# Gated linear attention layer, latent attention layer and final normalisation

A Trainium2 kernel in raw Bass, and a series of changes to it. Each change is traced through the code, then its result is given.

SP streams weight units into the four slots of `w_raw`; ACT writes a rounded copy to `w_hi`, DVE writes the remainder to `w_lo`, and PE multiplies both parts into eight PSUM banks. The counters `raw_ready`, `hi_ready`, `lo_ready` and `unit_done` carry each unit from SP through ACT and DVE to PE and back to the ring. The first layer runs eight steps of 24 units, each with level-wise decayed scores, followed by the `w_o` projection; the second layer runs eight steps of 16 units, followed by the `w_out` projection. The input `x` arrives in column groups of `h`, is turned by PE transposes and is split in the same way as the weights. Every order between engines comes from an explicit semaphore wait, and banks 2 and 3 are used in turn by several stages.

## The inputs

The reference program's inputs, by name, type and shape:

~~~text
x: float32 [1, 256, 2048]
norm_g: float32 [2, 2048]
hg_w_in: float32 [1, 2048, 12288]
hg_g_norm: float32 [1, 256]
hg_w_out: float32 [1, 4096, 2048]
hg_lb: float32 [2, 2048]
kv_in_norm_g: float32 [2048]
w_kv_down: float32 [2048, 576]
kv_norm_g: float32 [512]
w_kv_up: float32 [512, 8192]
mla_w_in: float32 [1, 2048, 4864]
mla_q_norm_g: float32 [1, 768]
mla_w_q_up: float32 [1, 768, 6144]
mla_w_out: float32 [1, 4096, 2048]
final_norm_g: float32 [2048]
~~~

## The kernel

This version passes the check below. Parts that the changes do not touch are left out, as marked.

~~~python
import concourse.bass as bass
from concourse import mybir
from contextlib import ExitStack
TOKENS = 256
TILES = TOKENS // 128
D_MODEL = 2048
D_INNER = 4096
KEY_DIM = 128
HG_HEADS = 16
HG_VAL = 256
Q_LORA = 768
KV_LORA = 512
NOPE = 128
ROPE = 64
V_DIM = 128
EPS = 1e-6
ATT_SCALE = float(NOPE + ROPE) ** -0.5
MASKED = -1e30
SMALLEST_F = 1e-19
KT = D_MODEL // 128
KT_INNER = D_INNER // 128
KT_Q = Q_LORA // 128
KT_C = KV_LORA // 128
UNIT = 1024
UNIT_Q = 1152
RING = 4
AHEAD = 3
STEPS = 8
A_UNITS = 24
B_UNITS = 16
GROUPS = D_MODEL // 512
O_UNITS = KT_INNER // 2
KV_UNITS = 8
CQ_UNITS = 12
ROPE_UNITS = 2
C_UNITS = KV_UNITS + CQ_UNITS + ROPE_UNITS
# ... lines 37 to 41 left out
UNITS = OUT0 + GROUPS * O_UNITS
LEVELS = 8
LEVELS_AT = 9
SCORES_AT = (18, 19)
OUT_AT = 22
CONST_COLS = 128 + 128 + 256 + 256 + 384
LEVEL_COLS = (LEVELS - 1) * 128
MASK_COLS = LEVEL_COLS + 2 * 128
PAIR = 2 * TOKENS
GAIN_COLS = 3 * KT + KT_C + KT_Q + 2 + 2 * HG_HEADS
def build(nc, w_a, w_o, w_c, w_bkv, w_bq, w_bg, w_out, x, consts, masks, gains, final_g, out, h_store):
    fp32 = mybir.dt.float32
    f32r = mybir.dt.float32r
    ALU = mybir.AluOpType
    ACT = mybir.ActivationFunctionType
    AX = mybir.AxisListType
    ds = bass.ds
    ctx = ExitStack()
    with ctx:
        def sb(name, shape, dt=fp32, stack=ctx):
            return stack.enter_context(nc.sbuf_tensor(name, shape, dt))
        def sem(name):
            return ctx.enter_context(nc.semaphore(name))
# ... lines 65 to 107 left out
        levels_mem = ExitStack()
        level_scores = sb("level_scores", [128, LEVEL_COLS], stack=levels_mem)
        levels_mem.close()
        att_lo = sb("att_lo", [128, 2, TILES, 128], f32r, stack=a_mem)
        cross_lo = sb("cross_lo", [128, 2, 128], f32r, stack=a_mem)
        sb("levels_rest", [128, LEVEL_COLS - (2 * TILES + 2) * 128], stack=a_mem)
        both_tiles = sb("both_tiles", [128, 2, 128], stack=a_mem)
        att = ranges[:, 0:512].rearrange("p (e t n) -> p e t n", e=2, t=TILES)
        cross_own = sb("cross_own", [128, 2 * 128 + 2 * TILES], stack=a_mem)
        cross_whole = cross_own[:, 0:256].rearrange("p (e n) -> p e n", e=2)
        own = cross_own[:, 256:256 + 2 * TILES]
        att_hi = sb("att_hi", [128, 2, TILES, 128], f32r, stack=a_mem)
        cross_hi = sb("cross_hi", [128, 2, 128], f32r, stack=a_mem)
        val_hi = sb("val_hi", [128, TILES, 512], f32r, stack=a_mem)
        val_lo = sb("val_lo", [128, TILES, 512], f32r, stack=a_mem)
        gate = sb("gate", [128, TILES, 512], stack=a_mem)
        a_mem.close()
        b_mem = ExitStack()
        cT_hi = sb("cT_hi", [128, KT_C, TOKENS], f32r, stack=b_mem)
        cT_lo = sb("cT_lo", [128, KT_C, TOKENS], f32r, stack=b_mem)
        cqT_hi = sb("cqT_hi", [128, KT_Q, TOKENS], f32r, stack=b_mem)
        cqT_lo = sb("cqT_lo", [128, KT_Q, TOKENS], f32r, stack=b_mem)
        k_nope = sb("k_nope", [128, 4, TOKENS], stack=b_mem)
# ... lines 131 to 146 left out
        f_mem = ExitStack()
        h_fin = sb("h_fin", [128, TILES, D_MODEL], stack=f_mem)
        final_sb = sb("final_sb", [128, D_MODEL], stack=f_mem)
        f_mem.close()
        ps = ctx.enter_context(nc.psum_tensor("ps", [128, 8 * 512], fp32))
        def bank(b, n=1):
            return ps[:, b * 512:(b + n) * 512]
        raw_ready = [sem(f"raw_ready{i}") for i in range(RING)]
        x_ready = [sem(f"x_ready{g}") for g in range(GROUPS)]
        x_first = sem("x_first")
        ident_ready = sem("ident_ready")
        gain_ready = sem("gain_ready")
        const_ready = sem("const_ready")
        x_again = [sem(f"x_again{g}") for g in range(GROUPS)]
        h_stored = sem("h_stored")
        h_back = [sem(f"h_back{g}") for g in range(GROUPS)]
        gain_back = sem("gain_back")
        out_stored = sem("out_stored")
        hi_ready = sem("hi_ready")
# ... lines 166 to 254 left out
        def slot(base, n):
            return (base + n) % RING
        def known(v):
            return isinstance(v, int)
        def lo_part(dve, dst, src, gain, high):
            return dve.scalar_tensor_tensor(out=dst, in0=src, scalar=gain, in1=high.bitcast(fp32),
                                            op0=ALU.mult, op1=ALU.subtract)
        def b_cols(n):
            return UNIT_Q if 4 <= n % B_UNITS < 8 else UNIT
        def half(ap, level, i):
            return ap.rearrange("p e (b i m) -> p e b i m", i=2, m=1 << level)[:, :, :, i, :]
        def q_side(mem, head=slice(0, 2)):
            return mem[:, :].rearrange("p (c e r n) -> p r e c n", c=2, e=2, r=2)[:, 1, head]
        def tile_side(mem, tile, side):
            return mem[:, :].rearrange("p (c e r n) -> p c r e n", c=2, e=2, r=2)[:, tile if side else 1 - tile, side]
        def tokens_half(tile, side, level):
            return half(tile_side(ranges, tile, side), level, side ^ tile)
        def last_token(ap, tile):
            m = ap.shape[-1]
            return ap[:, :, :, 0:1] if tile else ap[:, :, :, m - 1:m]
        def places(level, mem):
            dst = qk_dec[:, level].rearrange("p e r n -> p (e r) n")
            src = mem[:, :].rearrange("p (c x n) -> p c x n", c=2, n=128)
            if level == LEVELS - 1:
                return [(dst, src[:, 1])]
            return [(half(dst, level, 1 - c), half(src[:, c], level, 1 - c)) for c in range(2)]
        def unit_gains(unit):
# ... lines 282 to 290 left out
            elif B0 <= unit < OUT0 and (unit - B0) % B_UNITS >= 8:
                gain, rows, kt = g_mla, 2, 2 * ((unit - B0) % B_UNITS - 8)
            else:
                return None
            width = UNIT // rows
            return [(gain[:, kt + e:kt + e + 1], slice(e * width, (e + 1) * width)) for e in range(rows)]
        def unit_number(base, i, per, n):
            return base + i * per + n if known(i) else base + n
        def x_bank(pair):
            return 2 + pair % 6
        @block.sync
        def _(sp):
            x_rows = x.rearrange("(t p) n -> p t n", p=128)
            def load_x(g, done, cols=slice(0, 512)):
                cols = slice(g * 512 + cols.start, g * 512 + cols.stop)
                sp.dma_start(h[:, :, cols], x_rows[:, :, cols]).then_inc(done, 16)
            def load(unit, s, src, cols):
                if not known(unit) or unit >= RING:
                    sp.wait_ge(lo_ready, unit - (RING - 1))
                sp.dma_start(w_raw[:, s, 0:cols], src).then_inc(raw_ready[s], 16)
            sp.dma_start(ident, consts[:, 0:128]).then_inc(ident_ready, 16)
            load_x(0, x_first, slice(0, 256))
            load(0, 0, w_a[0], UNIT)
            sp.dma_start(gain_sb[:, :], gains).then_inc(gain_ready, 16)
            load_x(0, x_ready[0], slice(256, 512))
            for n in range(1, GROUPS):
                load_x(n, x_ready[n])
                load(n, n, w_a[n], UNIT)
            for n in range(RING, 2 * RING):
                load(n, n - RING, w_a[n], UNIT)
            sp.dma_start(const_sb[:, 128:], consts[:, 128:]).then_inc(const_ready, 16)
            sp.dma_start(mask_sb[:, :], masks).then_inc(const_ready, 16)
            with sp.Fori(2, STEPS * A_UNITS // RING) as i:
                for n in range(RING):
                    load(i * RING + n, n, w_a[i * RING + n], UNIT)
            for n in range(RING):
                load(WO0 + n, slot(WO0, n), w_o[n], UNIT)
            sp.wait_ge(cross_done, STEPS)
            def store_stream(g):
                sp.wait_ge(h_ready, TILES * (g + 1))
                cols = slice(g * 512, (g + 1) * 512)
                sp.dma_start(h_store.rearrange("(t p) n -> p t n", p=128)[:, :, cols], h[:, :, cols]).then_inc(h_stored, 16)
            for i in range(1, GROUPS * O_UNITS // RING):
                if i >= 6 and (i - 6) % 4 == 0:
                    store_stream((i - 6) // 4)
                if i <= GROUPS:
                    load_x(i - 1, x_again[i - 1])
                for n in range(RING):
                    load(WO0 + i * RING + n, n, w_o[i * RING + n], UNIT)
# ... lines 340 to 347 left out
            for n in range(2 * RING):
                load(OUT0 + n, slot(OUT0, n), w_out[n], UNIT)
            sp.wait_ge(yb_lo, STEPS)
            sp.wait_ge(h_stored, 16 * GROUPS)
            for i in range(2, GROUPS * O_UNITS // RING):
                if i < 2 + GROUPS:
                    cols = slice((i - 2) * 512, (i - 1) * 512)
                    sp.dma_start(h_fin[:, :, cols], h_store.rearrange("(t p) n -> p t n", p=128)[:, :, cols]).then_inc(h_back[i - 2], 16)
                if i == 2 + GROUPS:
                    sp.dma_start(final_sb[:, :], final_g.partition_broadcast(128)).then_inc(gain_back, 16)
                for n in range(RING):
                    load(OUT0 + i * RING + n, slot(OUT0, n), w_out[i * RING + n], UNIT)
            for part in range(TILES * GROUPS):
                tile, g = divmod(part, GROUPS)
                cols = slice(g * 512, (g + 1) * 512)
                sp.wait_ge(fin_scaled, part + 1)
                sp.dma_start(out[0, tile * 128:(tile + 1) * 128, cols], h_fin[:, tile, cols]).then_inc(out_stored, 16)
            sp.wait_ge(out_stored, TILES * GROUPS * 16)
        @block.gpsimd
        def _(pool):
            pool.memset(minus_half[:, :], -0.5).then_inc(half_ready, 1)
            pool.wait_ge(half_ready, 1)
            def rsqrt(dst, n, done):
                pool.tensor_tensor(dst[:, 0:n], ms[:, 0:n], minus_half[:, 0:n], ALU.pow).then_inc(done, 1)
# ... lines 372 to 408 left out
        def _(act):
            def split_hi(base, i, per, n, cols=UNIT):
                s = slot(base, n)
                turn = (base + n - s) // RING + 1
                act.wait_ge(raw_ready[s], i * (per // RING * 16) + 16 * turn)
                if not known(i) or base + i * per + n >= RING:
                    act.wait_ge(unit_done, i * per + (base + n - RING + 1))
                for gain, at in unit_gains(unit_number(base, i, per, n)) or [(1.0, slice(0, cols))]:
                    last = act.activation(w_hi[:, s, at], w_raw[:, s, at], ACT.Copy, scale=gain)
                last.then_inc(hi_ready, 1)
            def mean(n, src, width, done):
                act.activation(ms[:, 0:n], src, ACT.Copy, scale=1.0 / width, bias=EPS).then_inc(done, 1)
            def c_mean(src, square, done):
                for t in range(TILES):
                    act.activation(ms[:, t:t + 1], src[:, t:t + 1], ACT.Copy, scale=r_h2[:, square, t:t + 1],
                                   bias=EPS).then_inc(done, 1)
            def x_hi(pair):
                act.wait_ge(turned, pair + 1)
                for e in range(2):
                    kt = 2 * pair + e
                    act.activation(nT_hi[:, kt, :], bank(x_bank(pair))[:, e * TOKENS:(e + 1) * TOKENS], ACT.Copy,
                                   scale=g_hg[:, kt:kt + 1]).then_inc(n_hi, 1)
            def x_squares(g):
                if g == 0:
                    act.wait_ge(x_first, 16)
                act.wait_ge(x_ready[g], 16)
                for t in range(TILES):
                    if g:
                        act.wait_ge(sq_done, TILES * g + t - 1)
                    act.activation((kq, level_scores)[t][:, 0:512], h[:, t, g * 512:(g + 1) * 512], ACT.Square,
                                   accum_out=sums[:, 8 + 4 * t + g:9 + 4 * t + g]).then_inc(sq_done, 1)
            split_hi(A0, 0, A_UNITS, 0)
            act.wait_ge(gain_ready, 16)
            x_hi(0)
            x_hi(1)
            for n in range(1, AHEAD):
                split_hi(A0, 0, A_UNITS, n)
            def y_out(jp):
                def gate_sigmoid():
                    act.wait_ge(unit_done, jp * A_UNITS + A_UNITS)
                    for t in range(TILES):
                        last = act.activation(gate[:, t, :], bank(4 + t), ACT.Sigmoid, scale=r_x[:, t:t + 1])
                    last.then_inc(gsig_ready, 1)
                def turned_hi():
                    act.wait_ge(yturn_done, jp + 1)
                    for c in range(4):
                        last = act.activation(aT_hi[:, ds(jp * 4 + c, 1), :], ps[:, 4 * 512 + c * 256:4 * 512 + (c + 1) * 256],
                                              ACT.Copy, scale=g_o[:, c % 2:c % 2 + 1])
                    last.then_inc(y_hi, 1)
                return gate_sigmoid, turned_hi
            def a_step(j, first):
                if not first:
                    gate_sigmoid, turned_hi = y_out(j - 1)
                for n in range(A_UNITS):
                    split_hi(A0, j, A_UNITS, n + AHEAD)
                    if first and n + 2 < KT // 2:
                        x_hi(n + 2)
# ... lines 466 to 502 left out
                    if n == 17:
                        act.wait_ge(unit_done, j * A_UNITS + 16)
                        for t in range(TILES):
                            last = act.activation(val_hi[:, t, :], bank(2 + t), ACT.Copy, scale=r_x[:, t:t + 1])
                        last.then_inc(val_ready, 1)
                    if n == SCORES_AT[1]:
                        act.wait_ge(own_added, j + 1)
                        act.activation(att_hi[:, :, :, :], att[:, :, :, :], ACT.Copy)
                        act.activation(cross_hi[:, :, :].rearrange("p e n -> p (e n)"), cross_own[:, 0:256],
                                       ACT.Copy).then_inc(att_rounded, 1)
                    if n == OUT_AT:
                        act.wait_ge(o_done, j + 1)
# ... lines 515 to 524 left out
            def h_squares(g, stream, done):
                for t in range(TILES):
                    act.wait_ge(h_ready, TILES * (done - 1) + t + 1)
                    act.activation(bank(6 + t), stream[:, t, g * 512:(g + 1) * 512], ACT.Square,
                                   accum_out=sums[:, 8 + 4 * t + g:9 + 4 * t + g]).then_inc(h_sq, 1)
            def turned_stream_hi(g):
                act.wait_ge(stream_turned, g + 1)
                act.activation(nT_hi[:, 4 * g:4 * g + 4, :].rearrange("p c t -> p (c t)"), bank(4, 2),
                               ACT.Copy).then_inc(stream_hi, 1)
# ... lines 534 to 577 left out
            def yb_out(jp):
                def gate_sigmoid():
                    act.wait_ge(unit_done, jp * B_UNITS + (B0 + B_UNITS))
                    for t in range(TILES):
                        last = act.activation(gate_b[:, t, :], bank(2 + t), ACT.Sigmoid, scale=r_h[:, t:t + 1])
                    last.then_inc(gbsig_ready, 1)
                def turned_hi():
                    act.wait_ge(ybturn_done, jp + 1)
                    act.activation(aT_hi[:, ds(jp * 4, 4), :].rearrange("p c t -> p (c t)"), bank(6, 2), ACT.Copy).then_inc(yb_hi, 1)
                return gate_sigmoid, turned_hi
# ... lines 588 to 639 left out
        def _(dve):
            def split_lo(base, i, per, n, cols=UNIT):
                s = slot(base, n)
                dve.wait_ge(hi_ready, i * per + (base + n + 1))
                gains = unit_gains(unit_number(base, i, per, n))
                if gains is None:
                    last = dve.tensor_tensor(w_lo[:, s, 0:cols], w_raw[:, s, 0:cols], w_hi[:, s, 0:cols].bitcast(fp32),
                                             ALU.subtract)
                for gain, at in gains or []:
                    last = lo_part(dve, w_lo[:, s, at], w_raw[:, s, at], gain, w_hi[:, s, at])
                last.then_inc(lo_ready, 1)
            def x_lo(pair):
                dve.wait_ge(n_hi, 2 * pair + 2)
                for e in range(2):
                    kt = 2 * pair + e
                    lo_part(dve, nT_lo[:, kt, :], bank(x_bank(pair))[:, e * TOKENS:(e + 1) * TOKENS], g_hg[:, kt:kt + 1],
                            nT_hi[:, kt, :]).then_inc(n_lo, 1)
            def layer_logits():
                dve.tensor_tensor(lb_tmp[:, 2, :], lb_in[:, 0:HG_HEADS], lb_in[:, HG_HEADS:], ALU.max).then_inc(lb_step, 1)
                dve.wait_ge(lb_step, 1)
                for layer in range(2):
                    dve.tensor_tensor(lb_tmp[:, layer, :], lb_in[:, layer * HG_HEADS:(layer + 1) * HG_HEADS],
                                      lb_tmp[:, 2, :], ALU.subtract).then_inc(lb_step, 1)
            def lower_bounds():
                dve.wait_ge(lb_exp, 1)
                dve.tensor_tensor(lb_tmp[:, 2, :], lb_tmp[:, 0, :], lb_tmp[:, 1, :], ALU.add).then_inc(lb_step, 1)
                dve.wait_ge(lb_step, 4)
                dve.reciprocal(lb_tmp[:, 2, :], lb_tmp[:, 2, :]).then_inc(lb_step, 1)
                dve.wait_ge(lb_step, 5)
                dve.tensor_tensor(lb[:, :], lb_tmp[:, 0, :], lb_tmp[:, 2, :], ALU.mult).then_inc(lb_step, 1)
                dve.wait_ge(lb_step, 6)
                dve.tensor_scalar(one_lb[:, :], lb[:, :], -1.0, 1.0, ALU.mult, ALU.add).then_inc(lb_step, 1)
            def factor_diagonal(r, norm):
                dve.wait_ge(norm_ready, norm)
                for t in range(TILES):
                    last = dve.tensor_scalar(diag[:, t * 128:(t + 1) * 128], ident, r[:, t:t + 1], None, ALU.mult)
                last.then_inc(diag_ready, 1)
            def take_factor(b, norm):
                dve.wait_ge(factor_done, norm)
                dve.tensor_copy(row_factor[:, :], bank(b)[:, 0:TOKENS]).then_inc(factor_ready, 1)
                dve.wait_ge(factor_ready, norm)
            def by_factor(dst, src, heads):
                return dve.tensor_tensor(dst.rearrange("p (i t) -> p i t", i=heads), src.rearrange("p (i t) -> p i t", i=heads),
                                         row_factor[:, None, :].to_broadcast([128, heads, TOKENS]), ALU.mult)
            def stream_sum(squares_done, squares, done):
                dve.wait_ge(squares_done, squares)
                dve.tensor_reduce(h_sums[:, :], sums[:, 8:16].rearrange("p (t g) -> p t g", t=TILES), AX.X,
                                  ALU.add).then_inc(h_sum, 1)
            dve.memset(ones[:, :], 1.0)
            split_lo(A0, 0, A_UNITS, 0)
            dve.wait_ge(gain_ready, 16)
            x_lo(0)
            x_lo(1)
            for n in range(1, AHEAD):
                split_lo(A0, 0, A_UNITS, n)
            def y_out(jp):
                def gated():
                    dve.wait_ge(gsig_ready, jp + 1)
                    for t in range(TILES):
                        last = dve.scalar_tensor_tensor(out=gate[:, t, :], in0=bank(4 + t), scalar=r_x[:, t:t + 1],
                                                        in1=gate[:, t, :], op0=ALU.mult, op1=ALU.mult)
                    last.then_inc(silu_ready, 1)
                    dve.wait_ge(silu_ready, jp + 1)
                    dve.wait_ge(o_norm, jp + 1)
                    for t in range(TILES):
                        for e in range(2):
                            cols = gate[:, t, e * HG_VAL:(e + 1) * HG_VAL]
                            i = 2 * t + e
                            last = dve.scalar_tensor_tensor(
                                out=cols, in0=ps[:, 6 * 512 + i * HG_VAL:6 * 512 + (i + 1) * HG_VAL],
                                scalar=rnorm[:, i:i + 1], in1=cols, op0=ALU.mult, op1=ALU.mult)
                    last.then_inc(y_ready, 1)
                def turned_lo():
                    dve.wait_ge(y_hi, jp + 1)
                    for c in range(4):
                        last = lo_part(dve, aT_lo[:, ds(jp * 4 + c, 1), :], ps[:, 4 * 512 + c * 256:4 * 512 + (c + 1) * 256],
                                       g_o[:, c % 2:c % 2 + 1], aT_hi[:, ds(jp * 4 + c, 1), :])
                    last.then_inc(y_lo, 1)
                return gated, turned_lo
            def a_step(j, first):
                def decayed(level):
                    dve.wait_ge(decay_ready, j * LEVELS + (level + 1))
                    if level == 0:
                        dve.wait_ge(q_ready, j + 1)
                        dve.wait_ge(k_ready, j + 1)
                    for into, tokens in places(level, kq):
                        last = dve.tensor_tensor(into, into, tokens, ALU.mult)
                    last.then_inc(qk_ready, 1)
                def take_scores(head):
                    base = (6, 0)[head] * 512
                    dve.wait_ge(score_done, j * 2 + (head + 1))
                    if head or not first:
                        dve.wait_ge(summed, j * 2 + head)
                    dve.tensor_tensor(level_scores[:, :], ps[:, base:base + LEVEL_COLS], mask_sb[:, 0:LEVEL_COLS],
                                      ALU.mult).then_inc(masked_ready, 1)
                    dve.wait_ge(masked_ready, j * 2 + (head + 1))
                    dve.tensor_reduce(both_tiles[:, head, :], level_scores[:, :].rearrange("p (l t) -> p t l", l=LEVELS - 1),
                                      AX.X, ALU.add).then_inc(summed, 1)
                    dve.wait_ge(summed, j * 2 + (head + 1))
                    dve.tensor_tensor(att[:, head, :, :], both_tiles[:, head, None, :].to_broadcast([128, TILES, 128]),
                                      mask_sb[:, LEVEL_COLS:].rearrange("p (t n) -> p t n", t=TILES),
                                      ALU.mult).then_inc(parted, 1)
                def add_own():
                    dve.wait_ge(cross_done, j + 1)
                    dve.tensor_copy(cross_own[:, :], bank(2)[:, 0:256 + 2 * TILES]).then_inc(cross_ready, 1)
                    dve.wait_ge(cross_ready, j + 1)
                    dve.wait_ge(parted, j * 2 + 2)
                    for head in range(2):
                        for tile in range(TILES):
                            i = TILES * head + tile
                            scores = att[:, head, tile, :]
                            last = dve.scalar_tensor_tensor(out=scores, in0=ident, scalar=own[:, i:i + 1], in1=scores,
                                                            op0=ALU.mult, op1=ALU.add)
                    last.then_inc(own_added, 1)
                    dve.wait_ge(att_rounded, j + 1)
                    for lo, whole, high in ((att_lo[:, :, :, :], att[:, :, :, :], att_hi[:, :, :, :]),
                                            (cross_lo[:, :, :], cross_whole, cross_hi[:, :, :])):
                        last = dve.tensor_tensor(lo, whole, high.bitcast(fp32), ALU.subtract)
                    last.then_inc(att_ready, 1)
                if not first:
                    gated, turned_lo = y_out(j - 1)
                for n in range(A_UNITS):
                    split_lo(A0, j, A_UNITS, n + AHEAD)
                    if first and n + 2 < KT // 2:
                        x_lo(n + 2)
                    if first and n == 2:
                        layer_logits()
# ... lines 767 to 776 left out
                    if n == 7:
                        dve.wait_ge(unit_done, j * A_UNITS + 8)
                        if first:
                            take_factor(6, 1)
                        for mem, b, done in ((ranges, 1, f_ready), (kq, 0, q_ready)):
                            dve.tensor_tensor(q_side(mem), bank(b).rearrange("p (e t n) -> p e t n", e=2, t=TILES),
                                              row_factor[:, :].rearrange("p (t n) -> p t n", t=TILES)[:, None]
# ... lines 784 to 793 left out
                    if LEVELS_AT <= n < LEVELS_AT + LEVELS:
                        decayed(n - LEVELS_AT)
                    if n == LEVELS_AT + LEVELS:
                        dve.wait_ge(qk_ready, j * LEVELS + LEVELS)
                        for tile in range(TILES):
                            k_mem = tile_side(kq, tile, 0)
                            last = dve.tensor_tensor(k_mem, k_mem, tile_side(kq, tile, 1), ALU.mult)
                        last.then_inc(own_ready, 1)
                    if n in SCORES_AT:
                        if first:
                            dve.wait_ge(const_ready, 2 * 16)
                        take_scores(SCORES_AT.index(n))
                    if n == 17:
                        dve.wait_ge(val_ready, j + 1)
                        for t in range(TILES):
                            last = lo_part(dve, val_lo[:, t, :], bank(2 + t), r_x[:, t:t + 1], val_hi[:, t, :])
                        last.then_inc(vlo_ready, 1)
                    if n == SCORES_AT[1]:
                        add_own()
            a_step(0, True)
            with dve.Fori(1, STEPS) as j:
                a_step(j, False)
            def residual(g, stream, loaded, banks, done):
                dve.wait_ge(loaded, 16)
                dve.wait_ge(unit_done, done)
                for t in range(TILES):
                    cols = stream[:, t, g * 512:(g + 1) * 512]
                    dve.tensor_tensor(cols, bank(banks + t), cols, ALU.add).then_inc(h_ready, 1)
            def turned_stream_lo(g):
                dve.wait_ge(stream_hi, g + 1)
                dve.tensor_tensor(nT_lo[:, 4 * g:4 * g + 4, :].rearrange("p c t -> p (c t)"), bank(4, 2),
                                  nT_hi[:, 4 * g:4 * g + 4, :].rearrange("p c t -> p (c t)").bitcast(fp32),
                                  ALU.subtract).then_inc(stream_lo, 1)
            gated, turned_lo = y_out(STEPS - 1)
            for g in range(GROUPS):
# ... lines 829 to 877 left out
            def yb_out(jp):
# ... lines 879 to 897 left out
                def turned_lo():
                    dve.wait_ge(yb_hi, jp + 1)
                    dve.tensor_tensor(aT_lo[:, ds(jp * 4, 4), :].rearrange("p c t -> p (c t)"), bank(6, 2),
                                      aT_hi[:, ds(jp * 4, 4), :].rearrange("p c t -> p (c t)").bitcast(fp32),
                                      ALU.subtract).then_inc(yb_lo, 1)
                return gated, turned_lo
            def b_step(j, first):
# ... lines 905 to 980 left out
        def _(pe):
            def natural(base, i, per, n, xT, kts, cols, banks, first, last):
                s = slot(base, n)
                pe.wait_ge(lo_ready, i * per + (base + n + 1))
                for e, kt in enumerate(kts):
                    w = slice(e * cols, (e + 1) * cols)
                    for t in range(TILES):
                        acc = bank(banks[t])[:, 0:cols]
                        tile = slice(t * 128, (t + 1) * 128)
                        pe.matmul(acc, xT[0][:, kt, tile], w_hi[:, s, w], start=first and e == 0, stop=False)
                        pe.matmul(acc, xT[0][:, kt, tile], w_lo[:, s, w], start=False, stop=False)
                        mm = pe.matmul(acc, xT[1][:, kt, tile], w_hi[:, s, w], start=False,
                                       stop=last and e == len(kts) - 1)
                return mm.then_inc(unit_done, 1)
            def turned_out(base, i, per, n, xT, parts):
                s = slot(base, n)
                pe.wait_ge(lo_ready, i * per + (base + n + 1))
                for place, kt, at, first, last in parts:
                    w = slice(place * 128, (place + 1) * 128)
                    acc = ps[:, at:at + TOKENS]
                    pe.matmul(acc, w_hi[:, s, w], xT[0][:, kt, :], start=first, stop=False, skip_group_check=True)
                    pe.matmul(acc, w_hi[:, s, w], xT[1][:, kt, :], start=False, stop=False, skip_group_check=True)
                    mm = pe.matmul(acc, w_lo[:, s, w], xT[0][:, kt, :], start=False, stop=last, skip_group_check=True)
                return mm.then_inc(unit_done, 1)
            nT = (nT_hi, nT_lo)
            aT = (aT_hi, aT_lo)
            cT = (cT_hi, cT_lo)
            cqT = (cqT_hi, cqT_lo)
            def turn_x(pair):
                pe.wait_ge(x_ready[pair // 2] if pair else x_first, 16)
                if pair >= 6:
                    pe.wait_ge(n_lo, 2 * (pair - 6) + 2)
                for e in range(2):
                    for t in range(TILES):
                        at = x_bank(pair) * 512 + e * TOKENS + t * 128
                        kt = 2 * pair + e
                        mm = pe.transpose(ps[:, at:at + 128], h[:, t, kt * 128:(kt + 1) * 128], ident)
                mm.then_inc(turned, 1)
            def turn_stream(g):
# ... lines 1020 to 1027 left out
            def factor_rows(b, norm):
                pe.wait_ge(diag_ready, norm)
                pe.matmul(bank(b)[:, 0:TOKENS], ones[:, :], diag[:, :], start=True, stop=True).then_inc(factor_done, 1)
# ... lines 1031 to 1033 left out
            def turn_y(src, first_bank, done):
                for c in range(4):
                    for t in range(TILES):
                        at = first_bank * 512 + c * TOKENS + t * 128
                        mm = pe.transpose(ps[:, at:at + 128], src[:, t, c * 128:(c + 1) * 128], ident)
                mm.then_inc(done, 1)
            def a_step(j, first):
                def scores(head):
                    pe.wait_ge(qk_ready, j * LEVELS + LEVELS)
                    base = (6, 0)[head] * 512
                    for level in range(LEVELS - 1):
                        mm = pe.matmul(ps[:, base + level * 128:base + (level + 1) * 128], qk_dec[:, level, head, 0, :],
                                       qk_dec[:, level, head, 1, :], start=True, stop=True)
                    mm.then_inc(score_done, 1)
                def cross_and_own():
                    pe.wait_ge(vlo_ready, j + 1)
                    pe.wait_ge(own_ready, j + 1)
                    for head in range(2):
                        pe.matmul(bank(2)[:, head * 128:(head + 1) * 128], qk_dec[:, LEVELS - 1, head, 0, :],
                                  qk_dec[:, LEVELS - 1, head, 1, :], start=True, stop=True)
                        for tile in range(TILES):
                            i = 256 + TILES * head + tile
                            mm = pe.matmul(bank(2)[:, i:i + 1], tile_side(kq, tile, 0)[:, head], ones[:, 0:1],
                                           start=True, stop=True)
                    mm.then_inc(cross_done, 1)
                for n in range(A_UNITS):
                    u = n % 8
                    kts = (2 * u, 2 * u + 1)
                    if n < 8:
# ... lines 1063 to 1066 left out
                        parts = [(4 * e + m, kts[e], m * TOKENS, u == 0 and e == 0 and m % 2 == 0, u == 7 and e == 1)
                                 for e in range(2) for m in range(4)]
                        turned_out(A0, j, A_UNITS, n, nT, parts)
                        if first and n + 2 < KT // 2:
                            turn_x(n + 2)
                        if first and n == 7:
                            factor_rows(6, 1)
                    elif n < 16:
                        if n == 8 and not first:
                            pe.wait_ge(vlo_ready, j)
                            pe.wait_ge(cross_ready, j)
                        natural(A0, j, A_UNITS, n, nT, kts, 512, (2, 3), u == 0, u == 7)
                    else:
                        if n == 16 and not first:
                            pe.wait_ge(y_lo, j)
                        natural(A0, j, A_UNITS, n, nT, kts, 512, (4, 5), u == 0, u == 7)
                    if n == 2 and not first:
                        pe.wait_ge(y_ready, j)
                        turn_y(gate, 4, yturn_done)
                    if n in SCORES_AT:
# ... lines 1087 to 1089 left out
                    if n == OUT_AT:
                        pe.wait_ge(att_ready, j + 1)
                        for e in range(2):
                            v = slice(e * HG_VAL, (e + 1) * HG_VAL)
                            at0, at1, cross = ([hi, lo] for hi, lo in ((att_hi[:, e, 0, :], att_lo[:, e, 0, :]),
                                                                      (att_hi[:, e, 1, :], att_lo[:, e, 1, :]),
                                                                      (cross_hi[:, e, :], cross_lo[:, e, :])))
                            for b, pairs in ((6, ((at0, 0),)), (7, ((cross, 0), (at1, 1)))):
                                for k, (a, t) in enumerate(pairs):
# ... lines 1099 to 1115 left out
                            pe.wait_ge(y_count, STEPS)
                        b = 2 * (g % 2)
                        natural(base, g, O_UNITS, n, aT, (2 * n, 2 * n + 1), 512, (b, b + 1), n == 0, n == O_UNITS - 1)
                        if n == 2:
                            turn(g)
            def wo_banks(g):
                if g == 0:
                    pe.wait_ge(o_sq, STEPS)
                else:
                    pe.wait_ge(vlo_ready, STEPS)
                    pe.wait_ge(cross_ready, STEPS)
            def wo_turn(g):
                if g == 0:
                    pe.wait_ge(y_ready, STEPS)
                    turn_y(gate, 4, yturn_done)
                else:
                    turn_stream(g - 1)
            project(WO0, 0, y_lo, wo_banks, wo_turn)
            def rotated(dst, src):
                return pe.matmul(dst, rotate, src, start=True, stop=True)
            for n in range(C_UNITS):
# ... lines 1137 to 1144 left out
                elif n < KV_UNITS + CQ_UNITS:
# ... lines 1146 to 1148 left out
                    natural(KV0, 0, 0, n, nT, range(4 * u, 4 * u + 4), 256, (5, 6), u == 0, u == 3)
                else:
                    u = n - KV_UNITS - CQ_UNITS
                    if u == 0:
# ... lines 1153 to 1166 left out
            def b_step(j, first):
# ... lines 1168 to 1179 left out
                def turn_probs(pair):
                    pe.wait_ge(p_ready, j * 2 + (pair + 1))
                    for i in range(2):
                        for c in range(3):
                            at = (4 + 2 * pair + i) * 512 + c * 128
                            mm = pe.transpose(ps[:, at:at + 128], prob[:, i, c * 128:(c + 1) * 128], ident)
                    mm.then_inc(pturn_done, 1)
# ... lines 1187 to 1195 left out
                for n in range(B_UNITS):
# ... lines 1197 to 1209 left out
                    elif n < 8:
                        if n == 4:
                            pe.wait_ge(kn_ready, j + 1)
                            if first:
                                pe.wait_ge(c_lo, KT_C + KT_Q)
                            else:
                                pe.wait_ge(yb_ready, j)
                        parts = []
                        for place in range(9):
                            kt, m = divmod((n - 4) * 9 + place, 6)
                            at = (4 * 512 + m * TOKENS) if m < 4 else (m - 4) * TOKENS
                            parts.append((place, kt, at, kt == 0 and m % 2 == 0, kt == KT_Q - 1))
                        turned_out(B0, j, B_UNITS, n, cqT, parts)
                    else:
                        if n == 8:
                            pe.wait_ge(v_ready, j + 1)
                        u = n - 8
                        natural(B0, j, B_UNITS, n, nT, (2 * u, 2 * u + 1), 512, (2, 3), u == 0, u == 7)
                    if n == 0 and first:
                        pe.wait_ge(c_scaled, 6)
                        for kt in range(KT_Q):
                            for t in range(TILES):
                                at = 4 * 512 + kt * TOKENS + t * 128
                                mm = pe.transpose(ps[:, at:at + 128], cq_nat[t][:, kt * 128:(kt + 1) * 128], ident)
                        mm.then_inc(c_turned, 1)
                        pe.wait_ge(const_ready, 2 * 16)
                        pe.wait_ge(kr_raw, 1)
                        rotated(bank(7)[:, 256:512], rot_sb[:, 0, :]).then_inc(kr_rot, 1)
                    if n == 2 and not first:
                        pe.wait_ge(yb_ready, j)
                        turn_y(gate_b, 6, ybturn_done)
                    if n == 8:
                        pe.wait_ge(qr_raw, j + 1)
                        rotated(bank(1), q_rope[:, :, :].rearrange("p i t -> p (i t)")).then_inc(qr_rot, 1)
                    if n == 10:
# ... lines 1245 to 1263 left out
            def out_banks(g):
                if g == 1:
                    pe.wait_ge(bsilu_ready, STEPS)
            def out_turn(g):
                if g == 0:
                    pe.wait_ge(yb_ready, STEPS)
                    turn_y(gate_b, 6, ybturn_done)
            project(OUT0, GROUPS, yb_lo, out_banks, out_turn)
def token_order():
    import numpy as np
    return np.concatenate([np.arange(128), np.arange(TOKENS - 1, 127, -1)])
def score_masks():
    import numpy as np
    s, t = np.arange(128)[:, None], np.arange(128)[None, :]
    masks = [(s ^ t) >> level == 1 for level in range(LEVELS - 1)] + [s < t, s > t]
    return np.ascontiguousarray(np.concatenate(masks, axis=1).astype(np.float32))
def constants():
# ... lines 1281 to 1288 left out
    ang = np.tile((pos[:, None] * freq[None, :]).astype(np.float32)[token_order()].T, (4, 1))
# ... lines 1290 to 1293 left out
def units(w, rows_per_unit, cols):
    import numpy as np
    k, n = w.shape
    a = w.reshape(k // (128 * rows_per_unit), rows_per_unit, 128, n // cols, cols)
    return np.ascontiguousarray(a.transpose(3, 0, 2, 1, 4)).reshape(n // cols, -1, 128, rows_per_unit * cols)
def by_column(v):
    return v.reshape(-1, 128).T
def kernel(x, norm_g, hg_w_in, hg_g_norm, hg_w_out, hg_lb, kv_in_norm_g, w_kv_down, kv_norm_g,
# ... lines 1302 to 1338 left out
    args = {k: nc.dram_tensor(k, v.shape, mybir.dt.from_np(v.dtype), kind="ExternalInput").ap()
            for k, v in arrays.items()}
    args["out"] = nc.dram_tensor("out", (1, TOKENS, D_MODEL), mybir.dt.float32, kind="ExternalOutput").ap()
    args["h_store"] = nc.dram_tensor("h_store", (TOKENS, D_MODEL), mybir.dt.float32, kind="Internal").ap()
# ... lines 1343 to 1346 left out
~~~

## The check

Each version is built for the chip and then run in the instruction-level simulator with its race detector on. The run must end, and the outputs must be finite and agree with the reference within bounds. A version can fail by a data race (a PSUM bank conflict among them), a semaphore race, a deadlock, NaN or inf, wrong values, a read of memory that it has not written, or a refusal by the build. The simulator fills memory that was never written with NaN and refuses most reads of bytes that still belong to an earlier tile.

## Change 1, to the kernel above

~~~diff
--- before.py
+++ after.py
@@ -8,6 +8,7 @@
 KEY_DIM = 128
 HG_HEADS = 16
 HG_VAL = 256
+MLA_HEADS = 32
 Q_LORA = 768
 KV_LORA = 512
 NOPE = 128
@@ -114,10 +115,9 @@
         both_tiles = sb("both_tiles", [128, 2, 128], stack=a_mem)
         att = ranges[:, 0:512].rearrange("p (e t n) -> p e t n", e=2, t=TILES)
         cross_own = sb("cross_own", [128, 2 * 128 + 2 * TILES], stack=a_mem)
-        cross_whole = cross_own[:, 0:256].rearrange("p (e n) -> p e n", e=2)
-        own = cross_own[:, 256:256 + 2 * TILES]
         att_hi = sb("att_hi", [128, 2, TILES, 128], f32r, stack=a_mem)
         cross_hi = sb("cross_hi", [128, 2, 128], f32r, stack=a_mem)
+        own = cross_own[:, 256:256 + 2 * TILES]
         val_hi = sb("val_hi", [128, TILES, 512], f32r, stack=a_mem)
         val_lo = sb("val_lo", [128, TILES, 512], f32r, stack=a_mem)
         gate = sb("gate", [128, TILES, 512], stack=a_mem)
@@ -153,7 +153,6 @@
             return ps[:, b * 512:(b + n) * 512]
         raw_ready = [sem(f"raw_ready{i}") for i in range(RING)]
         x_ready = [sem(f"x_ready{g}") for g in range(GROUPS)]
-        x_first = sem("x_first")
         ident_ready = sem("ident_ready")
         gain_ready = sem("gain_ready")
         const_ready = sem("const_ready")
@@ -309,7 +308,7 @@
                     sp.wait_ge(lo_ready, unit - (RING - 1))
                 sp.dma_start(w_raw[:, s, 0:cols], src).then_inc(raw_ready[s], 16)
             sp.dma_start(ident, consts[:, 0:128]).then_inc(ident_ready, 16)
-            load_x(0, x_first, slice(0, 256))
+            load_x(0, x_ready[0], slice(0, 256))
             load(0, 0, w_a[0], UNIT)
             sp.dma_start(gain_sb[:, :], gains).then_inc(gain_ready, 16)
             load_x(0, x_ready[0], slice(256, 512))
@@ -429,9 +428,7 @@
                     act.activation(nT_hi[:, kt, :], bank(x_bank(pair))[:, e * TOKENS:(e + 1) * TOKENS], ACT.Copy,
                                    scale=g_hg[:, kt:kt + 1]).then_inc(n_hi, 1)
             def x_squares(g):
-                if g == 0:
-                    act.wait_ge(x_first, 16)
-                act.wait_ge(x_ready[g], 16)
+                act.wait_ge(x_ready[g], 16 if g else 32)
                 for t in range(TILES):
                     if g:
                         act.wait_ge(sq_done, TILES * g + t - 1)
@@ -720,7 +717,6 @@
                 def decayed(level):
                     dve.wait_ge(decay_ready, j * LEVELS + (level + 1))
                     if level == 0:
-                        dve.wait_ge(q_ready, j + 1)
                         dve.wait_ge(k_ready, j + 1)
                     for into, tokens in places(level, kq):
                         last = dve.tensor_tensor(into, into, tokens, ALU.mult)
@@ -753,7 +749,7 @@
                     last.then_inc(own_added, 1)
                     dve.wait_ge(att_rounded, j + 1)
                     for lo, whole, high in ((att_lo[:, :, :, :], att[:, :, :, :], att_hi[:, :, :, :]),
-                                            (cross_lo[:, :, :], cross_whole, cross_hi[:, :, :])):
+                                            (cross_lo[:, :, :], cross_own[:, 0:256].rearrange("p (e n) -> p e n", e=2), cross_hi[:, :, :])):
                         last = dve.tensor_tensor(lo, whole, high.bitcast(fp32), ALU.subtract)
                     last.then_inc(att_ready, 1)
                 if not first:
@@ -800,8 +796,6 @@
                             last = dve.tensor_tensor(k_mem, k_mem, tile_side(kq, tile, 1), ALU.mult)
                         last.then_inc(own_ready, 1)
                     if n in SCORES_AT:
-                        if first:
-                            dve.wait_ge(const_ready, 2 * 16)
                         take_scores(SCORES_AT.index(n))
                     if n == 17:
                         dve.wait_ge(val_ready, j + 1)
@@ -1007,7 +1001,7 @@
             cT = (cT_hi, cT_lo)
             cqT = (cqT_hi, cqT_lo)
             def turn_x(pair):
-                pe.wait_ge(x_ready[pair // 2] if pair else x_first, 16)
+                pe.wait_ge(x_ready[pair // 2], 32 if pair == 1 else 16)
                 if pair >= 6:
                     pe.wait_ge(n_lo, 2 * (pair - 6) + 2)
                 for e in range(2):
@@ -1073,8 +1067,7 @@
                             factor_rows(6, 1)
                     elif n < 16:
                         if n == 8 and not first:
-                            pe.wait_ge(vlo_ready, j)
-                            pe.wait_ge(cross_ready, j)
+                            pe.wait_ge(val_ready, j)
                         natural(A0, j, A_UNITS, n, nT, kts, 512, (2, 3), u == 0, u == 7)
                     else:
                         if n == 16 and not first:
@@ -1122,8 +1115,7 @@
                 if g == 0:
                     pe.wait_ge(o_sq, STEPS)
                 else:
-                    pe.wait_ge(vlo_ready, STEPS)
-                    pe.wait_ge(cross_ready, STEPS)
+                    pe.wait_ge(val_ready, STEPS)
             def wo_turn(g):
                 if g == 0:
                     pe.wait_ge(y_ready, STEPS)
@@ -1232,7 +1224,6 @@
                                 at = 4 * 512 + kt * TOKENS + t * 128
                                 mm = pe.transpose(ps[:, at:at + 128], cq_nat[t][:, kt * 128:(kt + 1) * 128], ident)
                         mm.then_inc(c_turned, 1)
-                        pe.wait_ge(const_ready, 2 * 16)
                         pe.wait_ge(kr_raw, 1)
                         rotated(bank(7)[:, 256:512], rot_sb[:, 0, :]).then_inc(kr_rot, 1)
                     if n == 2 and not first:
~~~

The change drops `x_first` and counts both column-group-0 loads of `x` on `x_ready[0]`, removes the `q_ready` and two `const_ready` waits, and replaces `vlo_ready` and `cross_ready` waits with `val_ready`. Two things are to be checked: whether `x_ready[0]` at 16 guarantees that `turn_x(0)` finds columns 0 to 255 of `h` landed, and whether DVE's reads of banks 2 and 3 finish before `natural` overwrites them.

`load_x(0, x_ready[0], slice(0, 256))` and `load_x(0, x_ready[0], slice(256, 512))` each add 16 to `x_ready[0]`, and SP waits for nothing between them, so both are in flight together. Each spans 128 partitions and runs on 16 DMA engines, which each add 1 as their own share lands. For pair 0 the expression `32 if pair == 1 else 16` gives 16. Eight engines that have finished both loads make 16 while the other eight have finished neither; the Trainium skill's page "DMA: Bandwidth & Descriptors" warns of two DMAs in flight on one semaphore. Either load can meet the wait in `turn_x(0)`, so PE can transpose columns of `h` that have not landed.

DVE reads banks 2 and 3 for `val_lo` at n = 17 and bank 2 for `cross_own` at n = 19. `natural` waits at unit 8 for `lo_ready` at 24j + 9. DVE has issued only 24j + 3 splits when step j - 1 ends, so both reads come earlier on its FIFO queue. This place holds; the semaphore race is at `x_ready[0]`.

Verdict: it fails with a semaphore race.

Result: the version failed with a semaphore race.

~~~text
SemaphoreRace: PE (I-3080) waits for semaphore $104 x_ready0 >= 16, which can be met by SP (I-53) (incremented it to 16) and also by SP (I-56) (incremented it to 32): on hardware the wait may pass after either.
~~~

## Change 2, to the kernel above

~~~diff
--- before.py
+++ after.py
@@ -8,6 +8,7 @@
 KEY_DIM = 128
 HG_HEADS = 16
 HG_VAL = 256
+MLA_HEADS = 32
 Q_LORA = 768
 KV_LORA = 512
 NOPE = 128
@@ -114,10 +115,9 @@
         both_tiles = sb("both_tiles", [128, 2, 128], stack=a_mem)
         att = ranges[:, 0:512].rearrange("p (e t n) -> p e t n", e=2, t=TILES)
         cross_own = sb("cross_own", [128, 2 * 128 + 2 * TILES], stack=a_mem)
-        cross_whole = cross_own[:, 0:256].rearrange("p (e n) -> p e n", e=2)
-        own = cross_own[:, 256:256 + 2 * TILES]
         att_hi = sb("att_hi", [128, 2, TILES, 128], f32r, stack=a_mem)
         cross_hi = sb("cross_hi", [128, 2, 128], f32r, stack=a_mem)
+        own = cross_own[:, 256:256 + 2 * TILES]
         val_hi = sb("val_hi", [128, TILES, 512], f32r, stack=a_mem)
         val_lo = sb("val_lo", [128, TILES, 512], f32r, stack=a_mem)
         gate = sb("gate", [128, TILES, 512], stack=a_mem)
@@ -720,7 +720,6 @@
                 def decayed(level):
                     dve.wait_ge(decay_ready, j * LEVELS + (level + 1))
                     if level == 0:
-                        dve.wait_ge(q_ready, j + 1)
                         dve.wait_ge(k_ready, j + 1)
                     for into, tokens in places(level, kq):
                         last = dve.tensor_tensor(into, into, tokens, ALU.mult)
@@ -753,7 +752,7 @@
                     last.then_inc(own_added, 1)
                     dve.wait_ge(att_rounded, j + 1)
                     for lo, whole, high in ((att_lo[:, :, :, :], att[:, :, :, :], att_hi[:, :, :, :]),
-                                            (cross_lo[:, :, :], cross_whole, cross_hi[:, :, :])):
+                                            (cross_lo[:, :, :], cross_own[:, 0:256].rearrange("p (e n) -> p e n", e=2), cross_hi[:, :, :])):
                         last = dve.tensor_tensor(lo, whole, high.bitcast(fp32), ALU.subtract)
                     last.then_inc(att_ready, 1)
                 if not first:
@@ -800,8 +799,6 @@
                             last = dve.tensor_tensor(k_mem, k_mem, tile_side(kq, tile, 1), ALU.mult)
                         last.then_inc(own_ready, 1)
                     if n in SCORES_AT:
-                        if first:
-                            dve.wait_ge(const_ready, 2 * 16)
                         take_scores(SCORES_AT.index(n))
                     if n == 17:
                         dve.wait_ge(val_ready, j + 1)
@@ -1073,8 +1070,7 @@
                             factor_rows(6, 1)
                     elif n < 16:
                         if n == 8 and not first:
-                            pe.wait_ge(vlo_ready, j)
-                            pe.wait_ge(cross_ready, j)
+                            pe.wait_ge(val_ready, j)
                         natural(A0, j, A_UNITS, n, nT, kts, 512, (2, 3), u == 0, u == 7)
                     else:
                         if n == 16 and not first:
@@ -1122,8 +1118,7 @@
                 if g == 0:
                     pe.wait_ge(o_sq, STEPS)
                 else:
-                    pe.wait_ge(vlo_ready, STEPS)
-                    pe.wait_ge(cross_ready, STEPS)
+                    pe.wait_ge(val_ready, STEPS)
             def wo_turn(g):
                 if g == 0:
                     pe.wait_ge(y_ready, STEPS)
@@ -1232,7 +1227,6 @@
                                 at = 4 * 512 + kt * TOKENS + t * 128
                                 mm = pe.transpose(ps[:, at:at + 128], cq_nat[t][:, kt * 128:(kt + 1) * 128], ident)
                         mm.then_inc(c_turned, 1)
-                        pe.wait_ge(const_ready, 2 * 16)
                         pe.wait_ge(kr_raw, 1)
                         rotated(bank(7)[:, 256:512], rot_sb[:, 0, :]).then_inc(kr_rot, 1)
                     if n == 2 and not first:
~~~

The change removes DVE's `q_ready` wait and two `const_ready` waits, replaces two pairs of `vlo_ready` and `cross_ready` waits with `val_ready`, and inlines `cross_whole`. Two things are to be checked: whether DVE's reads of banks 2 and 3 finish before `natural` overwrites them, and whether the query half of `kq` is written before `decayed` multiplies it at level 0.

In step j - 1 DVE reads banks 2 and 3 for `val_lo` at n = 17 and bank 2 for `cross_own` at n = 19. ACT's reads for `val_hi` are covered by `val_ready`. At unit 8 `natural` also waits for `lo_ready` at 24j + 9. DVE issues three splits before the steps and 24 in each, so step j - 1 ends at 24j + 3 and the needed split follows both reads on DVE's FIFO queue. For the `w_o` groups, `wo_turn(0)` waits for `y_ready` at 8, which `y_out(STEPS - 1)` supplies after DVE's last step. The banks are free.

DVE itself writes `q_side(kq)` at n = 7, and `decayed(0)` reads it at n = 9. The `split_lo` calls of n = 8 and n = 9 put at least two DVE instructions between. The Trainium skill's page "VectorE: DVE Perf Modes" states that one intervening DVE instruction removes a stale same-engine read. `k_ready`, which DVE raises at n = 8 behind that write, still guards the key half and orders the read of the query half too.

The masks and constants precede the loads of units 8 onward on the same 16 DMA engines, whose strongly ordered increments cover them. ACT's split of unit 21 waits for the full count of `raw_ready[1]`, 96. DVE's split of that unit follows it at n = 18, ahead of `take_scores(0)`, and PE's unit 21 of step 0, ahead of `rotated`, waits for DVE's split.

Verdict: it passes the check.

Result: the version passed the check.

## Change 3, to the kernel above

~~~diff
--- before.py
+++ after.py
@@ -800,8 +800,6 @@
                             last = dve.tensor_tensor(k_mem, k_mem, tile_side(kq, tile, 1), ALU.mult)
                         last.then_inc(own_ready, 1)
                     if n in SCORES_AT:
-                        if first:
-                            dve.wait_ge(const_ready, 2 * 16)
                         take_scores(SCORES_AT.index(n))
                     if n == 17:
                         dve.wait_ge(val_ready, j + 1)
@@ -1073,8 +1071,7 @@
                             factor_rows(6, 1)
                     elif n < 16:
                         if n == 8 and not first:
-                            pe.wait_ge(vlo_ready, j)
-                            pe.wait_ge(cross_ready, j)
+                            pe.wait_ge(val_ready, j)
                         natural(A0, j, A_UNITS, n, nT, kts, 512, (2, 3), u == 0, u == 7)
                     else:
                         if n == 16 and not first:
~~~

The change removes DVE's `const_ready` wait before `take_scores`, and makes PE wait for `val_ready` instead of `vlo_ready` and `cross_ready` before unit 8 of later steps. Two things are to be checked: whether `mask_sb` has fully landed when `take_scores` first reads it, and whether DVE's reads of banks 2 and 3 from the previous step are complete before `natural` restarts those banks.

SP issues the `mask_sb` load before the loop that loads units 8 onward, and all of these DMAs span 128 partitions, hence 16 DMA engines. The Trainium skill's page "DMA: Bandwidth & Descriptors" states that an engine's semaphore increment lands only after every earlier write from that engine. At n = 18 of step 0 DVE first runs `split_lo` for unit 21, which waits for `hi_ready` at 22. ACT's split of that unit waits for `raw_ready[1]` at 16 * 6 = 96, the full count of units 1, 5, 9, 13, 17 and 21. Every engine has then landed its share of the masks, so `take_scores(0)` reads complete data.

In step j - 1 DVE reads banks 2 and 3 for `val_lo` at n = 17 and bank 2 for `cross_own` at n = 19. Before unit 8 of step j, `natural` waits for `lo_ready` at 24j + 9. DVE's splits number 24j + 3 at the end of step j - 1, so the ninth unit's split stands behind both reads on its FIFO queue. `val_ready` at j covers ACT's reads, and the banks are free.

Verdict: it passes the check.

Result: the version passed the check.

## Change 4, on top of change 2

~~~diff
--- before.py
+++ after.py
@@ -429,8 +429,6 @@
                     act.activation(nT_hi[:, kt, :], bank(x_bank(pair))[:, e * TOKENS:(e + 1) * TOKENS], ACT.Copy,
                                    scale=g_hg[:, kt:kt + 1]).then_inc(n_hi, 1)
             def x_squares(g):
-                if g == 0:
-                    act.wait_ge(x_first, 16)
                 act.wait_ge(x_ready[g], 16)
                 for t in range(TILES):
                     if g:
~~~

The change removes ACT's wait for `x_first` in `x_squares(0)` and leaves only the wait for `x_ready[0]`. Two things are to be checked: whether an earlier ACT wait orders `x_squares(0)` after the load of columns 0 to 255 of `h`, and whether `x_ready[0]` at 16 guarantees that columns 256 to 511 have landed.

ACT's own instruction stream, right after `x_squares` is defined, holds `split_hi(A0, 0, A_UNITS, 0)`, the `gain_ready` wait, `x_hi(0)` and `x_hi(1)`, so each call of `x_squares` stands behind them. `x_hi(0)` waits for `turned` at 1. PE raises that count on the last transpose of `turn_x(0)`, which in the version it starts from waits for `x_first` at 16. One load alone counts on `x_first`: columns 0 to 255, over 128 partitions and 16 DMA engines, so 16 is its full count. The chain from SP through PE to ACT orders `x_squares(0)` after those columns.

`load_x(0, x_ready[0], slice(256, 512))` is the single load of group 0 on `x_ready[0]`; with g = 0 its offset is 0, so it covers columns 256 to 511. Its 16 increments, one from each engine, make 16 only when all of it has landed, and the kept wait asks for that count. `x_squares(0)` reads `h[:, t, 0:512]`, and both halves are present before either activation starts.

Verdict: it passes the check.

Result: the version passed the check.

## Change 5, to the kernel above

~~~diff
--- before.py
+++ after.py
@@ -1007,7 +1007,7 @@
             cT = (cT_hi, cT_lo)
             cqT = (cqT_hi, cqT_lo)
             def turn_x(pair):
-                pe.wait_ge(x_ready[pair // 2] if pair else x_first, 16)
+                pe.wait_ge(x_ready[pair // 2], 16)
                 if pair >= 6:
                     pe.wait_ge(n_lo, 2 * (pair - 6) + 2)
                 for e in range(2):
@@ -1046,7 +1046,7 @@
                                        qk_dec[:, level, head, 1, :], start=True, stop=True)
                     mm.then_inc(score_done, 1)
                 def cross_and_own():
-                    pe.wait_ge(vlo_ready, j + 1)
+                    pe.wait_ge(val_ready, j + 1)
                     pe.wait_ge(own_ready, j + 1)
                     for head in range(2):
                         pe.matmul(bank(2)[:, head * 128:(head + 1) * 128], qk_dec[:, LEVELS - 1, head, 0, :],
~~~

The change makes `turn_x(0)` wait for `x_ready[0]` instead of `x_first`, and makes `cross_and_own` wait for `val_ready` instead of `vlo_ready`. Two things are to be checked: whether `x_ready[0]` at 16 guarantees that columns 0 to 255 of `h` have landed, and whether DVE's `val_lo` reads of bank 2 are complete before `cross_and_own` writes that bank.

SP issues columns 0 to 255 of `h` on `x_first` and afterwards columns 256 to 511 on `x_ready[0]`, both over 128 partitions and 16 DMA engines. An engine's semaphore increment is a strongly ordered write that lands only after that engine's earlier writes. With one increment from each engine, `x_ready[0]` at 16 therefore covers the first load as well, and `turn_x(0)` reads landed data.

ACT raises `val_ready` to j + 1 once `val_hi` is written, and two engines now wait for that same count. DVE then reads `bank(2 + t)` for `val_lo` at n = 17, while PE in `cross_and_own` writes `bank(2)[:, head * 128:(head + 1) * 128]`. PE's other wait, `own_ready`, is raised under `if n == LEVELS_AT + LEVELS:`, which is also n = 17 but stands above the `val_lo` block. It covers DVE only up to the instruction before the read with t = 0.

In step 0 both counts reach 1 with that read still to come. DVE and PE use all 128 partitions of bank 2 with nothing between them, which is a data race and, on the chip, a bank collision.

Verdict: it fails with a data race.

Result: the version failed with a data race.

~~~text
PsumBankConflict: PSUM bank conflict (core 0): PE WRITE(ps) and the earlier DVE READ(ps) both use PSUM bank 2, partitions 0-31, and nothing orders them: the earlier instruction is DVE instruction #72 and engine PE is only synchronized with DVE instructions through #71. Two engines may not access one 2048-byte PSUM bank within the same 32-partition quadrant at the same time, reads included and whether or not their bytes overlap (here partitions 0-127 on DVE and 0-127 on PE): the bank is one single-ported RAM per partition and the hardware does not arbitrate. On trn2 the NEFF runs to completion and NRT reports TRAINIUM_NC_ERROR_TYPE_PSUM_COLLISION (NRT_EXEC_COMPLETED_WITH_ERR, code 1004), a colliding read can return corrupted data and a colliding Activation or DVE write is mostly dropped; measured for every pairing of a PE write, an Activation read or write and a DVE read or write in one block, clean across quadrants and across banks. Order the two with a semaphore wait, or put them on different banks. (neuron-cc's scheduler fences such pairs, in a pass concourse does not run; Tile serializes the accesses to each PSUM bank.)
[cut]
~~~

## Change 6, to the kernel above

~~~diff
--- before.py
+++ after.py
@@ -1122,8 +1122,7 @@
                 if g == 0:
                     pe.wait_ge(o_sq, STEPS)
                 else:
-                    pe.wait_ge(vlo_ready, STEPS)
-                    pe.wait_ge(cross_ready, STEPS)
+                    pe.wait_ge(val_ready, STEPS)
             def wo_turn(g):
                 if g == 0:
                     pe.wait_ge(y_ready, STEPS)
@@ -1232,7 +1231,6 @@
                                 at = 4 * 512 + kt * TOKENS + t * 128
                                 mm = pe.transpose(ps[:, at:at + 128], cq_nat[t][:, kt * 128:(kt + 1) * 128], ident)
                         mm.then_inc(c_turned, 1)
-                        pe.wait_ge(const_ready, 2 * 16)
                         pe.wait_ge(kr_raw, 1)
                         rotated(bank(7)[:, 256:512], rot_sb[:, 0, :]).then_inc(kr_rot, 1)
                     if n == 2 and not first:
~~~

The change makes `wo_banks` wait for `val_ready` instead of `vlo_ready` and `cross_ready` for groups after the first, and removes PE's `const_ready` wait before the first `rotated` call in `b_step`. Two things are to be checked: whether DVE's last reads of banks 2 and 3 finish before `project` overwrites them, and whether an earlier wait orders the constants and masks loads before `rotated`.

In its eighth step DVE reads banks 2 and 3 for `val_lo` at n = 17 and bank 2 for the `cross_own` copy at n = 19. Group 1 of `project` takes banks from `b = 2 * (g % 2)`, which are 2 and 3. Before it, at unit 2 of group 0, `turn(g)` runs `wo_turn(0)`, which waits for `y_ready` at 8. `gated` adds 1 for each `jp`, and the eighth belongs to `y_out(STEPS - 1)`, made after DVE's step loop, so it stands behind both reads on DVE's FIFO queue. `val_ready` at 8 covers ACT's reads for `val_hi`. The banks are free for `natural`.

The constants and the masks are the two loads on `const_ready`, 16 each. DVE still waits for 32 at n = 18 of step 0, ahead of `take_scores(0)`. Its split of unit 22 follows at n = 19 and raises `lo_ready` to 23. PE's unit 22 of step 0 waits for 23 in `natural`, and `b_step` follows all eight of those steps on PE. `rotated` therefore runs after both loads have landed.

Verdict: it passes the check.

Result: the version passed the check.

## Change 7, to the kernel above

~~~diff
--- before.py
+++ after.py
@@ -720,7 +720,6 @@
                 def decayed(level):
                     dve.wait_ge(decay_ready, j * LEVELS + (level + 1))
                     if level == 0:
-                        dve.wait_ge(q_ready, j + 1)
                         dve.wait_ge(k_ready, j + 1)
                     for into, tokens in places(level, kq):
                         last = dve.tensor_tensor(into, into, tokens, ALU.mult)
@@ -753,7 +752,7 @@
                     last.then_inc(own_added, 1)
                     dve.wait_ge(att_rounded, j + 1)
                     for lo, whole, high in ((att_lo[:, :, :, :], att[:, :, :, :], att_hi[:, :, :, :]),
-                                            (cross_lo[:, :, :], cross_whole, cross_hi[:, :, :])):
+                                            (cross_lo[:, :, :], cross_own[:, 0:256].rearrange("p (e n) -> p e n", e=2), cross_hi[:, :, :])):
                         last = dve.tensor_tensor(lo, whole, high.bitcast(fp32), ALU.subtract)
                     last.then_inc(att_ready, 1)
                 if not first:
~~~

The change removes DVE's `q_ready` wait before level 0 of `decayed`, and writes the `cross_whole` view inline as a rearranged slice of `cross_own`. Two things are to be checked: whether the remaining waits on `decay_ready` and `k_ready` order `decayed` after the write of the query half of `kq`, and whether the inline slice names the same elements in the same shape as `cross_whole`.

The remaining `k_ready` wait still guards the query half, whose writer is DVE itself: at n = 7 the loop over `((ranges, 1, f_ready), (kq, 0, q_ready))` multiplies bank 0 by `row_factor` into `q_side(kq)`. `decayed(0)` reads it at n = `LEVELS_AT` = 9. The two are on one FIFO queue, and between them DVE runs `split_lo` for unit 11 at n = 8 and for unit 12 at n = 9. Each issues at least one instruction. A same-engine read can be stale on DVE directly behind its writer; here DVE itself raises `k_ready` at n = 8, behind the write, so its `k_ready` wait ahead of the read covers the query half. The key half keeps its `k_ready` wait, so level 0 multiplies written data.

`cross_own` has 2 * 128 + 2 * 2 = 260 columns. `cross_whole` was `cross_own[:, 0:256]` rearranged with e = 2, and the inline text is the same slice with the same pattern, shape 128 by 2 by 128. `cross_lo` and `cross_hi` have that shape too. The subtraction still stands after the `att_rounded` wait, so it reads the same elements in the same order.

Verdict: it passes the check.

Result: the version passed the check.

## Change 8, on top of change 2

~~~diff
--- before.py
+++ after.py
@@ -1004,7 +1004,7 @@
             cT = (cT_hi, cT_lo)
             cqT = (cqT_hi, cqT_lo)
             def turn_x(pair):
-                pe.wait_ge(x_ready[pair // 2] if pair else x_first, 16)
+                pe.wait_ge(x_ready[pair // 2], 16)
                 if pair >= 6:
                     pe.wait_ge(n_lo, 2 * (pair - 6) + 2)
                 for e in range(2):
~~~

The change makes `turn_x(0)` wait for `x_ready[0]` instead of `x_first`, so PE no longer waits for `x_first`. Two things are to be checked: whether `x_ready[0]` at 16 guarantees that columns 0 to 255 of `h` have landed before the transposes read them, and whether `turned` reaching 1 still tells `x_hi(0)` that its bank holds correct data.

SP issues `load_x(0, x_first, slice(0, 256))`, then unit 0, the gains and `load_x(0, x_ready[0], slice(256, 512))`; unit 0 is below `RING`, so no wait holds these up. Both loads of `x` span 128 partitions and use all 16 DMA engines. Each engine consumes its ring in order, and its semaphore increment is a strongly ordered write that lands after every earlier write of that engine. A single load of group 0 counts on `x_ready[0]`, so 16 takes one increment from every engine, and every share of columns 0 to 255 has landed by then.

`turn_x(0)` makes four transposes, for `kt` 0 and 1 and two token tiles. They read columns 0 to 255 and fill the 512 columns of `x_bank(0)`, which is bank 2. The last one carries `then_inc(turned, 1)`, and PE completes its matmuls in program order, so `turned` at 1 means that all four are done. `x_hi(0)` waits for 1 before reading bank 2, and the transposes behind it stood after the `x_ready[0]` wait. Its data are correct.

Verdict: it passes the check.

Result: the version passed the check.

## Change 9, on top of change 2

~~~diff
--- before.py
+++ after.py
@@ -310,8 +310,8 @@
                 sp.dma_start(w_raw[:, s, 0:cols], src).then_inc(raw_ready[s], 16)
             sp.dma_start(ident, consts[:, 0:128]).then_inc(ident_ready, 16)
             load_x(0, x_first, slice(0, 256))
+            sp.dma_start(gain_sb[:, :], gains).then_inc(gain_ready, 16)
             load(0, 0, w_a[0], UNIT)
-            sp.dma_start(gain_sb[:, :], gains).then_inc(gain_ready, 16)
             load_x(0, x_ready[0], slice(256, 512))
             for n in range(1, GROUPS):
                 load_x(n, x_ready[n])
@@ -437,9 +437,9 @@
                         act.wait_ge(sq_done, TILES * g + t - 1)
                     act.activation((kq, level_scores)[t][:, 0:512], h[:, t, g * 512:(g + 1) * 512], ACT.Square,
                                    accum_out=sums[:, 8 + 4 * t + g:9 + 4 * t + g]).then_inc(sq_done, 1)
-            split_hi(A0, 0, A_UNITS, 0)
             act.wait_ge(gain_ready, 16)
             x_hi(0)
+            split_hi(A0, 0, A_UNITS, 0)
             x_hi(1)
             for n in range(1, AHEAD):
                 split_hi(A0, 0, A_UNITS, n)
@@ -686,9 +686,9 @@
                 dve.tensor_reduce(h_sums[:, :], sums[:, 8:16].rearrange("p (t g) -> p t g", t=TILES), AX.X,
                                   ALU.add).then_inc(h_sum, 1)
             dve.memset(ones[:, :], 1.0)
-            split_lo(A0, 0, A_UNITS, 0)
             dve.wait_ge(gain_ready, 16)
             x_lo(0)
+            split_lo(A0, 0, A_UNITS, 0)
             x_lo(1)
             for n in range(1, AHEAD):
                 split_lo(A0, 0, A_UNITS, n)
@@ -749,11 +749,6 @@
                             scores = att[:, head, tile, :]
                             last = dve.scalar_tensor_tensor(out=scores, in0=ident, scalar=own[:, i:i + 1], in1=scores,
                                                             op0=ALU.mult, op1=ALU.add)
-                    last.then_inc(own_added, 1)
-                    dve.wait_ge(att_rounded, j + 1)
-                    for lo, whole, high in ((att_lo[:, :, :, :], att[:, :, :, :], att_hi[:, :, :, :]),
-                                            (cross_lo[:, :, :], cross_own[:, 0:256].rearrange("p (e n) -> p e n", e=2), cross_hi[:, :, :])):
-                        last = dve.tensor_tensor(lo, whole, high.bitcast(fp32), ALU.subtract)
                     last.then_inc(att_ready, 1)
                 if not first:
                     gated, turned_lo = y_out(j - 1)
~~~

The change issues the `gain_sb` load and the first `x_hi` and `x_lo` calls earlier, and deletes from `add_own` the `own_added` increment, the `att_rounded` wait and the subtractions into `att_lo` and `cross_lo`. Two things are to be checked: whether ACT's wait for `own_added` is satisfied in every step, and whether `att_lo` and `cross_lo` are written before PE reads them.

At n = 19 ACT runs `act.wait_ge(own_added, j + 1)` and only then writes `att_hi` and `cross_hi`. The deleted `last.then_inc(own_added, 1)` is the increment that this wait counts. In step 0 ACT stops at the wait, with `att_hi` never written.

`add_own` still raises `att_ready`, now on the last of its four multiply-adds, and needs nothing from ACT's rounding. PE reaches that point: unit 22 needs `lo_ready` at 23, and the splits of unit 22 (n + `AHEAD` = 19 + 3) stand at the head of iteration 19 on ACT and on DVE, ahead of the stopped wait. At n = 22 PE passes `pe.wait_ge(att_ready, j + 1)` with 1 and takes `att_hi[:, e, 0, :]` through `at0`. Those bytes hold nothing. `att_lo` and `cross_lo` have lost their subtractions as well.

The missing increment would also deadlock the kernel, since ACT never splits unit 23 and DVE and PE then starve. PE's read comes first, because unit 22 needs only counts already reached. The version reads unwritten memory in `att_hi`.

Verdict: it reads memory that it has not written, or goes out of bounds.

Result: the version read memory that it had not written, or went out of bounds.

~~~text
RuntimeError: Attempt to read data for sbuf tensor att_hi (id: 39) accessed memory that's uninitialized
~~~
